# Two RWKV, SSD and mLSTM mixer layers, then an attention block

A Trainium2 kernel in Tile, and a series of changes to it. Each change is traced through the code, then its result is given.

Most weights stream from DRAM through `chunk`, which splits each 128 x 1024 piece into an F32R high part and a low remainder, and `mm` forms each product with them from three matmuls into a one-bank "d" tile. Each of the two layers runs a feed-forward half, a mixer stage and a second feed-forward half on the resident tile `x`, and `second` then adds modulated attention, convolution and a gated feed-forward. In the mixer stage `weave` interleaves the tracing of projections with generator functions such as `rwkv`, choosing by estimated clocks and named events. `rwkv` inverts triangular 64-token blocks by merging 16-wide blocks in two levels, then carries a state over four chunks. Order between engines comes from tracked tile dependencies, and tags with a fixed number of slots bound the live tiles.

## The inputs

The reference program's inputs, by name, type and shape:

~~~text
x: float32 [1, 256, 1024]
ffn1_norm: float32 [2, 1024]
ffn1_w_gate_up: float32 [2, 1024, 5632]
ffn1_w_down: float32 [2, 2816, 1024]
mix_norm: float32 [2, 1024]
w_in: float32 [2, 1024, 5144]
ssd_conv_w: float32 [2, 4, 1280]
ssd_conv_b: float32 [2, 1280]
ssd_dt_bias: float32 [2, 16]
ssd_a_log: float32 [2, 16]
ssd_d: float32 [2, 16]
ssd_norm: float32 [2, 1024]
mlstm_conv_w: float32 [2, 4, 512]
mlstm_conv_b: float32 [2, 512]
mlstm_wq: float32 [2, 4, 128, 128]
mlstm_wk: float32 [2, 4, 128, 128]
mlstm_wv: float32 [2, 4, 128, 128]
mlstm_gate_bias: float32 [2, 8]
mlstm_norm: float32 [2, 512]
rwkv_shift_mu: float32 [2, 1792]
rwkv_w0: float32 [2, 512]
rwkv_w_up: float32 [2, 64, 512]
rwkv_a0: float32 [2, 512]
rwkv_a_up: float32 [2, 64, 512]
rwkv_g_up: float32 [2, 128, 512]
rwkv_k_k: float32 [2, 512]
rwkv_k_a: float32 [2, 512]
rwkv_r_k: float32 [2, 8, 64]
rwkv_ln_w: float32 [2, 512]
rwkv_ln_b: float32 [2, 512]
w_out: float32 [2, 2048, 1024]
ffn2_norm: float32 [2, 1024]
ffn2_w_gate_up: float32 [2, 1024, 5632]
ffn2_w_down: float32 [2, 2816, 1024]
final_norm: float32 [1024]
c_2: float32 [1, 1024]
w_ada_2: float32 [1, 1024, 6144]
b_ada_2: float32 [1, 6144]
g_mix_2: float32 [1, 1024]
w_in_2: float32 [1, 1024, 3072]
conv_w_2: float32 [1, 3, 512]
conv_b_2: float32 [1, 512]
g_attn_out_2: float32 [1, 512]
g_conv_out_2: float32 [1, 512]
w_out_2: float32 [1, 1024, 1024]
g_ffn_2: float32 [1, 1024]
w_up_2: float32 [1, 1024, 5632]
ffn_conv_w_2: float32 [1, 3, 5632]
ffn_conv_b_2: float32 [1, 5632]
w_down_2: float32 [1, 2816, 1024]
g_final_2: float32 [1024]
~~~

## The kernel

This version passes the check below. Parts that the changes do not touch are left out, as marked.

~~~python
import math
import re
from contextlib import ExitStack
import concourse.bass as bass
import concourse.tile as tile
from concourse import mybir
F32 = mybir.dt.float32
F32R = mybir.dt.float32r
I32 = mybir.dt.int32
AF = mybir.ActivationFunctionType
OP = mybir.AluOpType
AX = mybir.AxisListType
PSUM = bass.MemoryType.PSUM
T = 256
D = 1024
DT = D // 128
FF = 2816
FT = FF // 128
LAYERS = 2
EPS = 1e-6
GN_EPS = 64e-5
DECAY = math.exp(-0.5)
NEG = -1e30
RING = 40
DENSE = 0.3
W_OUT = ((("rwkv0", "rwkv1"), (12, 13, 14, 15)), (("ssd",), (0, 1, 2, 3, 4, 5, 6, 7)), (("mlstm",), (8, 9, 10, 11)))
IN_TILES = (["wa", "gl"] + [f"{n}{j}" for n in "krv" for j in (0, 1)] + ["dtg"]
            + [f"{n}{j}" for n in "krv" for j in (2, 3)] + [f"xb{i}" for i in (8, 9, 0, 1, 2, 3, 4, 5, 6, 7)]
            + [f"z{i}" for i in range(8)] + [f"xm{i}" for i in range(4)] + [f"o{i}" for i in range(4)])
IN_INDEX = {n: i for i, n in enumerate(IN_TILES)}
N_BLOCKS = LAYERS * (2 * (2 * FT * DT + FT * DT) + len(IN_TILES) * DT + 16 * DT) \
    + (24 * DT + DT * DT + 2 * FT * DT + FT * DT)
N_CHUNKS = N_BLOCKS // 8
PARAMS = []
# ... lines 35 to 42 left out
PCOL = {}
# ... lines 44 to 47 left out
N_PCOLS = _n
CONSTS = [("ident", 128), ("causal", 128), ("notcausal", 128), ("amask", 256), ("half16", 2), ("low16", 2), ("ident16", 256),
          ("seg64", 256), ("seg128", 256), ("segneg", 256), ("half", 2), ("blk2", 128), ("sign", 1)]
CCOL = {}
# ... lines 52 to 55 left out
N_CCOLS = _n
def _program(tc, a, order, dbg=None):
# ... lines 58 to 60 left out
    V, S, G, PE = nc.vector, nc.scalar, nc.gpsimd, nc.tensor
    def pool(name, bufs=1, **kw):
        return es.enter_context(tc.tile_pool(name=name, bufs=bufs, **kw))
    const = pool("const")
    wp = pool("weights")
    act = pool("act")
    ps = pool("psum", 1, space=PSUM)
    dram = pool("dram", 1, space=bass.MemoryType.DRAM)
    x = const.tile([128, DT, T], F32, name="x")
    nc.sync.dma_start(x, a["xT"])
    par = const.tile([128, N_PCOLS], F32, name="par")
    nc.sync.dma_start(par, a["par"])
    cst = const.tile([128, N_CCOLS], F32, name="cst")
    nc.sync.dma_start(cst, a["cst"])
    ones = const.tile([128, 1], F32, name="ones")
    V.memset(ones, 1.0)
    mhalf = const.tile([128, 1], F32, name="mhalf")
    V.memset(mhalf, -0.5)
    def P(name, j=0, n=1):
        c = PCOL[name] + j
        return par[:, c:c + n]
    def C(name, j=0, n=None):
        c = CCOL[name] + j
        return cst[:, c:c + (dict(CONSTS)[name] - j if n is None else n)]
    ident = C("ident")
    chunks = {}
    def chunk(ci):
        if ci in chunks or ci >= N_CHUNKS:
            return
        raw = wp.tile([128, 1024], F32, name="raw", bufs=3)
        nc.sync.dma_start(raw, a["ws"][ci])
        hi = wp.tile([128, 1024], F32R, name="whi", bufs=3)
        lo = wp.tile([128, 1024], F32R, name="wlo", bufs=3)
        S.copy(hi, raw)
        V.tensor_sub(lo, raw, hi.bitcast(F32))
        chunks[ci] = (hi, lo)
    def block(mat, l, k, m):
        i = len(order)
        order.append((mat, l, k, m))
        ci, b = divmod(i, 8)
        for c in range(ci, ci + 3):
            chunk(c)
        hi, lo = chunks[ci]
        if b == 7:
            del chunks[ci - 1 if ci - 1 in chunks else ci]
        return hi[:, b * 128:b * 128 + 128], lo[:, b * 128:b * 128 + 128]
    def mm(p, blk, xh, xl, start, stop):
        h, lo = block(*blk)
        PE.matmul(p, h, xh, start=start, stop=False, skip_group_check=True)
        PE.matmul(p, h, xl, start=False, stop=False, skip_group_check=True)
        PE.matmul(p, lo, xh, start=False, stop=stop, skip_group_check=True)
    def bank():
        return ps.tile([128, 2, T], F32, name="d", bufs=3)
    def dense(p, mat, l, m, K, xs, k0=0):
        for k in range(K):
            mm(p, (mat, l, k0 + k, m), xs[0][:, k], xs[1][:, k], k == 0, k == K - 1)
    def dense2(mat, l, ms, K, xs, late=False):
        p = bank()
        if not late:
            for i, m in enumerate(ms):
                dense(p[:, i], mat, l, m, K, xs)
            return p
        for i, m in enumerate(ms):
            for k in range(K - 1):
                mm(p[:, i], (mat, l, k, m), xs[0][:, k], xs[1][:, k], i == 0 and k == 0, False)
        for i, m in enumerate(ms):
            mm(p[:, i], (mat, l, K - 1, m), xs[0][:, K - 1], xs[1][:, K - 1], False, True)
        return p
    def split(src, hi, lo):
        S.copy(hi, src)
        V.tensor_sub(lo, src, hi.bitcast(F32))
    def mps(shape=(128, 512), tag="m"):
        return ps.tile(list(shape), F32, name=tag, bufs=4 if tag == "m" else 1)
    def rsqrt(dst, m, n):
        G.tensor_tensor(dst, m, mhalf.to_broadcast([128, n]), op=OP.pow)
    def stat_rstd(accs, width, eps, chain=False):
        n = len(accs)
        p = mps(tag="st")
        for i, q in enumerate(accs):
            for t in range(2):
# ... lines 141 to 143 left out
        m = act.tile([128, 2, 4], F32, name="stm", bufs=2)
        def root(c0, c1):
            rsqrt(m[:, 1, c0:c1], m[:, 0, c0:c1], c1 - c0)
# ... lines 147 to 160 left out
        for i in range(n):
# ... lines 162 to 165 left out
            rb = act.tile([128, T], F32, name="rb", bufs=2)
# ... lines 167 to 169 left out
    def big(dtype=F32R):
        return act.tile([128, DT, T], dtype, name="big", bufs=4)
    def pair():
        return big(), big()
    def tmp():
        return act.tile([128, 2, T], F32, name="tmp", bufs=2)
    def new_acc():
        return act.tile([128, 2, T], F32, name="acc", bufs=2)
    def add_square(acc, js, src, gain=None):
        u = js[0] % 2
        a = acc[:, u:u + len(js)]
        sq = a if js[0] < 2 else tmp()[:, :len(js)]
        if gain:
            for i, j in enumerate(js):
                S.activation(sq[:, i], src[:, i], AF.Square, scale=P(gain, j))
        else:
            S.activation(sq, src, AF.Square)
        if js[0] >= 2:
            V.tensor_add(a, a, sq)
    OUTS = ((0, 1), (2, 3), (4, 5), (6,), (7,))
    def cut(t, js):
        return t[:, js[0]:js[-1] + 1]
    def prep(js, acc, xg=None, gain=None):
        add_square(acc, js, cut(x, js))
        if gain:
            for j in js:
                S.activation(xg[0][:, j], x[:, j], AF.Copy, scale=P(gain, j))
            for j in js:
                V.scalar_tensor_tensor(xg[1][:, j], x[:, j], P(gain, j), xg[0][:, j].bitcast(F32),
                                       op0=OP.mult, op1=OP.subtract)
    def normalize(rb, gain):
        xn = pair()
        for j in range(0, DT, 2):
            n = tmp()
            for i in (j, j + 1):
                V.scalar_tensor_tensor(n[:, i - j], x[:, i], P(gain, i), rb, op0=OP.mult, op1=OP.mult)
            split(n, xn[0][:, j:j + 2], xn[1][:, j:j + 2])
        return xn
    def ffn(l, which, acc, xg, next_gain):
        with tc.tile_pool(name=f"ffn{which}{l}", bufs=1) as fp:
            gu, dn = f"ffn{which}_w_gate_up", f"ffn{which}_w_down"
            rb, = stat_rstd([acc], D, EPS)
            xn = normalize(rb, f"ffn{which}_norm{l}")
            hh = fp.tile([128, FT, T], F32R, name="hh")
            hl = fp.tile([128, FT, T], F32R, name="hl")
            for t in range(FT):
                p = dense2(gu, l, (t, FT + t), DT, xg if t < 2 else xn, late=(t == 0))
                s = fp.tile([128, T], F32, name="s", bufs=2)
                h = fp.tile([128, T], F32, name="h", bufs=2)
                if t < 2:
                    g2 = fp.tile([128, T], F32, name="g2", bufs=2)
                    V.tensor_mul(g2, p[:, 0], rb)
                    S.activation(s, g2, AF.Silu)
                    V.tensor_mul(s, s, rb)
                else:
                    S.activation(s, p[:, 0], AF.Silu)
                V.tensor_mul(h, s, p[:, 1])
                split(h, hh[:, t], hl[:, t])
                if (l, which) == (LAYERS - 1, 2):
                    if t < 16:
                        ada_load(t)
                        ada(t)
                    else:
                        ada_load(t)
            if (l, which) == (LAYERS - 1, 2):
                ada_load(22)
                ada_load(23)
            last = (l, which) == (LAYERS - 1, 2)
            acc = new_acc()
            xg = new_acc() if last else pair()
            for js in OUTS:
                p = dense2(dn, l, js, FT, (hh, hl))[:, :len(js)]
                V.scalar_tensor_tensor(cut(x, js), p, 0.5, cut(x, js), op0=OP.mult, op1=OP.add)
                if last:
                    add_square(acc, js, cut(x, js))
                    add_square(xg, js, cut(x, js), "final_norm")
                else:
                    prep(js, acc, xg, next_gain)
        return acc, xg
    def conv_silu(p, raw, dst, w, b, js, taps):
        for i, j in enumerate(js):
            S.activation(dst[:, i], p[:, i], AF.Identity, bias=P(b, j), scale=P(w, j * taps + taps - 1))
        S.copy(raw, p)
        for i, j in enumerate(js):
            for k in range(taps - 2, -1, -1):
                d = taps - 1 - k
                V.scalar_tensor_tensor(dst[:, i, d:], raw[:, i, :T - d], P(w, j * taps + k), dst[:, i, d:],
                                       op0=OP.mult, op1=OP.add)
        S.activation(dst, dst, AF.Silu)
    def bc(ap, shape):
        return ap.to_broadcast(shape)
    def mixers(l, acc, xg):
        mx = ExitStack()
        mp = mx.enter_context(tc.tile_pool(name=f"mix{l}", bufs=1))
        def ring(*shape, dtype=F32):
            return mp.tile(list(shape), dtype, name="w2", bufs=RING)
        def weight(i):
            w = ring(128, 512)
            nc.sync.dma_start(w, a["small"][l, i])
            return w
        nka = mp.tile([128, 4], F32, name="nka")
        V.tensor_scalar(nka, P(f"k_a{l}", 0, 4), -1.0, None, op0=OP.mult)
        omm = mp.tile([128, 14], F32, name="omm")
        V.tensor_scalar(omm, P(f"mu{l}", 0, 14), -1.0, 1.0, op0=OP.mult, op1=OP.add)
        def shifted(src, dst, j):
            for i in range(2):
                S.activation(dst[:, i], src[:, i], AF.Copy, scale=omm[:, j + i:j + i + 1])
            raw = src
            if src.space == PSUM:
                raw = ring(128, 2, T)
                S.copy(raw, src)
            for i in range(2):
                V.scalar_tensor_tensor(dst[:, i, 1:], raw[:, i, :T - 1], P(f"mu{l}", j + i), dst[:, i, 1:],
                                       op0=OP.mult, op1=OP.add)
        def first(js, late):
            p = dense2("w_in", l, js, DT, xg, late)
            n = ring(128, 2, T)
            V.tensor_mul(n, p, bc(rb.unsqueeze(1), [128, 2, T]))
            return n
        rb, = stat_rstd([acc], D, EPS)
        xn = normalize(rb, f"mix_norm{l}")
        wagl = mp.tile([128, 2, T], F32, name="wagl")
        b = {"wagl": wagl, "wup": weight(0), "gup": weight(1), "nka": nka}
        shifted(first((0, 1), True), wagl, 12)
        S.activation(wagl[0:64, 0], wagl[0:64, 0], AF.Tanh)
        S.activation(wagl[:, 1], wagl[:, 1], AF.Sigmoid)
        def w_in(name):
            kind, i = re.match(r"([a-z]+)(\d*)", name).groups()
            m = IN_INDEX[name]
            if kind == "dtg":
                p = bank()[:, 0]
                dense(p, "w_in", l, m, DT, xn)
                b["dg"] = ring(128, 2, T)[:, 0]
                S.activation(b["dg"], p, AF.Identity, bias=P(f"dtg_b{l}"))
                return
            i = int(i)
            js = (i, i + 1)
            p = first((m, m + 1), False) if name == "k0" else dense2("w_in", l, (m, m + 1), DT, xn)
            if kind in ("r", "k", "v"):
                b[name] = ring(128, 2, T)
                shifted(p, b[name], {"r": 0, "k": 4, "v": 8}[kind] + i)
            elif kind == "xm":
                b["xm", i // 2], b["xc", i // 2] = ring(128, 2, T), ring(128, 2, T)
                conv_silu(p, b["xm", i // 2], b["xc", i // 2], f"xm_w{l}", f"xm_b{l}", js, 4)
            elif kind == "o":
                b["so", i // 2] = ring(128, 2, T)
                S.activation(b["so", i // 2], p, AF.Sigmoid)
            elif kind == "z":
                if i == 0:
                    b["sz"] = big(F32)
                S.activation(b["sz"][:, i:i + 2], p, AF.Silu)
            else:
                if i == 8:
                    b["xs"] = big(F32)
                    b["bcT"] = ring(128, 2, T)
                dst = cut(b["xs"], js) if i < 8 else b["bcT"]
                conv_silu(p, ring(128, 2, T), dst, f"xb_w{l}", f"xb_b{l}", js, 4)
        nxt = []
        def w_out(js, ks, last):
            p = bank()[:, :len(js)]
            for u, j in enumerate(js):
                for i, k in enumerate(ks):
                    hi, lo = b["y", k]
                    mm(p[:, u], ("w_out", l, k, j), hi, lo, i == 0, i == len(ks) - 1)
            V.tensor_add(cut(x, js), cut(x, js), p)
            if last:
                if js[0] == 0:
                    nxt.extend((new_acc(), pair()))
                prep(js, *nxt, f"ffn2_norm{l}")
# ... lines 339 to 348 left out
    def weave(work, gens):
        done, now = {}, 0.0
        chains = [[0.0, g, None] for g in gens]
        work = list(work)
        while work or chains:
            free = [c for c in chains if c[2] is None or c[2] in done]
            c = min(free, key=lambda c: max(c[0], done.get(c[2], 0.0))) if free else None
            if c:
                c[0] = max(c[0], done.get(c[2], 0.0))
            ready = work and all(n in done for n in work[0][1])
            if c and (not ready or c[0] <= now):
                c[2] = None
                try:
                    r = next(c[1])
                except StopIteration as e:
                    chains.remove(c)
                    done[e.value] = c[0]
                    continue
                if isinstance(r, str):
                    c[2] = r
                else:
                    c[0] += r
            else:
                name, need, cost, fn = work.pop(0)
                now = max([now] + [done[n] for n in need])
                fn()
                now += cost
                if name:
                    done[name] = now
    def rwkv(l, hf, mp, ring, b):
        hp = (2 * hf, 2 * hf + 1)
        wagl, wu, gu = b["wagl"], b["wup"], b["gup"]
        if hf:
            yield "v0"
        def two(name):
            return P(f"{name}{l}", 2 * hf, 2)
        sg, aa = ring(128, 2, T), ring(128, 2, T)
        pd, pa = mps(), mps()
        for j, h in enumerate(hp):
            PE.matmul(pd[:, j * T:(j + 1) * T], wu[0:64, h * 128:(h + 1) * 128], wagl[0:64, 0], start=True, stop=True)
            PE.matmul(pa[:, j * T:(j + 1) * T], wu[64:128, h * 128:(h + 1) * 128], wagl[64:128, 0], start=True, stop=True)
        for j, h in enumerate(hp):
            S.activation(sg[:, j], pd[:, j * T:(j + 1) * T], AF.Sigmoid, bias=P(f"w0{l}", h))
# ... lines 392 to 397 left out
        pinv, pex = lc, sg
        S.activation(pin, lc, AF.Exp, scale=-DECAY)
        S.activation(pinv, lc, AF.Exp, scale=DECAY)
        S.activation(pex, sg, AF.Exp, scale=-DECAY)
        pc = mp.tile([128, 2, 4], F32, name="pc", bufs=2)
        V.tensor_copy(pc, pin[:, :, 63:T:64])
# ... lines 404 to 415 left out
        st = mp.tile([128, 2, 8], F32, name="kkst", bufs=2)
# ... lines 417 to 438 left out
        def slot(t, same):
            v = t.rearrange("p (g e) s i -> p g (e s) i", e=2)
            return v[:, :, 0:4:3, :] if same else v[:, :, 1:3, :]
        def c64(t):
            return t.rearrange("p (m e i) -> p m e i", m=2, e=2)
        for j in range(2):
            V.tensor_mul(slot(bk[j], True), c64(k2[:, j]), c64(pinv[:, j]))
            V.tensor_mul(slot(bk[j], False), c64(aa[:, j]), c64(pinv[:, j]))
            V.tensor_mul(slot(qk[j], True), c64(r2[:, j]), c64(pin[:, j]))
            V.tensor_mul(slot(qk[j], False), c64(kk[:, j]), c64(pex[:, j]))
            yield 1.5
        am = mp.tile([128, 4, 4, 128], F32, name="am", bufs=2)
        for j in range(2):
            pp = [mps(), mps()]
            for c in range(4):
                for e in range(2):
                    lo = slice(e * 64, e * 64 + 64)
                    PE.matmul(pp[e][:, c * 128:c * 128 + 128], bk[j][lo, c].rearrange("p s i -> p (s i)"),
                              qk[j][lo, c].rearrange("p s i -> p (s i)"), start=True, stop=True)
            for e in range(2):
                V.tensor_mul(am[:, 2 * j + e].rearrange("p (m e) i -> p m (e i)", e=2),
                             pp[e].rearrange("p (m i) -> p m i", m=2), bc(C("amask").unsqueeze(1), [128, 2, 256]))
            yield 2.0
        UH = (slice(64, 128), slice(0, 64))
        KKS = (1, 0)
        grp = [slice(32 * i, 32 * i + 32) for i in range(4)]
        ex, et, sub, cols = ring(128, 16, 2, 16), ring(128, 16, 2, 16), ring(128, 2, 16, 16), []
        G.memset(ex, 0.0)
        msk = C("half16")
        amv = am.rearrange("p h (m e) (s i) -> p (h m) e s i", e=2, s=2)
        for i, g in enumerate(grp):
            e = 1 - i // 2
            src = amv[g, :, e, KKS[e], 32 * (i % 2):32 * (i % 2) + 32].rearrange("p s (b i) -> p s b i", b=2)
            V.tensor_mul(ex[g, :, :, 0:8].rearrange("p i b s -> p s b i"), src,
                         bc(msk[g].unsqueeze(1).unsqueeze(3), [32, 8, 2, 16]))
        V.transpose(et.rearrange("p i b s -> p (i b s)"), ex.rearrange("p i b s -> p (i b s)"))
        N, X = sub[:, 0], sub[:, 1]
        V.tensor_add(N, et[:, :, 0], et[:, :, 1])
        G.tensor_copy(X, C("ident16").rearrange("p (i j) -> p i j", i=16))
        yield 3.0
        rk = sq
        V.tensor_mul(rk, r2, k2)
        rki = mp.tile([128, 2, 2], F32, name="rki", bufs=2)
        for j, h in enumerate(hp):
# ... lines 483 to 488 left out
        bon = mp.tile([128, 8], F32, name="bon", bufs=2)
# ... lines 490 to 493 left out
        for c in range(3):
# ... lines 495 to 498 left out
            yield 1.0
        yield f"v{2 * hf}"
        v2 = b[f"v{2 * hf}"]
        uv = [ring(128, 2, 4, 64) for _ in range(2)]
        p = mps()
# ... lines 504 to 506 left out
        vb = ring(128, 8, 64)
        V.tensor_mul(vb, p.rearrange("p (g i) -> p g i", g=8), bc(bon.unsqueeze(2), [128, 8, 64]))
        for m in range(2):
            pv = p[:, m * 256:m * 256 + 256].rearrange("p (h i) -> p h i", h=4)
            S.copy(uv[m][0:64, 0], pv[0:64])
            S.copy(uv[m][64:128, 1], pv[64:128])
        yield 1.0
        tmp = mp.tile([128, 64], F32, name="tmp16", bufs=2)
        for j in range(15):
            sh = [128, 15 - j, j + 1]
            tv = tmp[:, :sh[1] * sh[2]].rearrange("p (i c) -> p i c", i=sh[1])
            V.tensor_mul(tv, bc(N[:, j + 1:, j:j + 1], sh), bc(X[:, j:j + 1, 0:j + 1], sh))
            V.tensor_sub(X[:, j + 1:, 0:j + 1], X[:, j + 1:, 0:j + 1], tv)
            if j % 3 == 2:
                yield 1.5
        Tm, TT = ring(128, 8, 64), ring(128, 8, 64)
        for dst, xv in ((Tm, X.rearrange("p i c -> p c i")), (TT, X)):
            G.memset(dst, 0.0)
            for h in range(2):
                S.activation(ex[:, :, h], xv, AF.Copy, scale=msk[:, h:h + 1])
            V.transpose(et.rearrange("p i b s -> p (i b s)"), ex.rearrange("p i b s -> p (i b s)"))
            for i, g in enumerate(grp):
                o = 32 * (i % 2)
                S.copy(dst[g, :, o:o + 32].rearrange("p s (b c) -> p s b c", b=2),
                       et[g, :, :, 0:8].rearrange("p c b s -> p s b c"))
            yield 2.0
        def abT(h, m, e):
            return am[UH[e], h, 2 * m + e, KKS[e] * 64:KKS[e] * 64 + 64]
        def g8(t):
            return t.rearrange("p (g i) -> p g i", g=8)
        for lev in range(2):
            Z = ring(128, 8, 64)
            G.memset(Z, 0.0)
            pz = mps()
            for g in range(8):
                for e in range(2):
                    PE.matmul(pz[UH[e], g * 64:g * 64 + 64], abT(g // 2, g % 2, e), Tm[UH[e], g], start=True, stop=True)
            yield 1.5
            if lev == 0:
                for u in range(2):
                    S.activation(Z[:, :, 32 * u:32 * u + 16], g8(pz)[:, :, 32 * u:32 * u + 16], AF.Copy,
                                 scale=C("low16", u, 1))
            else:
                for g in (grp[1], grp[3]):
                    S.copy(Z[g, :, 0:32], g8(pz)[g, :, 0:32])
            px, pt = mps() if lev < 1 else None, mps()
            for g in range(8):
                for e in range(2):
# ... lines 555 to 558 left out
            if lev < 1:
                V.tensor_sub(Tm, Tm, g8(px))
            V.tensor_sub(TT, TT, g8(pt))
            yield 1.0
        yn = ring(128, 2, 4, 64)
        s0 = None
        for c in range(4):
# ... lines 566 to 569 left out
            def h4(t):
                return t[:, w].rearrange("p (h i) -> p h i", h=4)
            x1 = mps()
            if c:
                for j in range(2):
                    PE.matmul(x1[:, j * 128:j * 128 + 128], qk[j][:, c].rearrange("p s i -> p (s i)"), s0[:, j],
                              start=(j == 0), stop=False, skip_group_check=True)
            for h in range(4):
                PE.matmul(x1[uh, h * 64:h * 64 + 64], am[vh, h, c, kks * 64:kks * 64 + 64], uv[m][vh, e, h],
                          start=(c == 0 and h == 0), stop=True, skip_group_check=True)
            R = mp.tile([128, 4, 64], F32, name="R", bufs=2)
            S.copy(R[uh], h4(x1)[uh])
            yield 1.5
            x2 = mps()
            for h in range(4):
                PE.matmul(x2[uh, h * 64:h * 64 + 64], TT[uh, 2 * h + m], R[uh, h], start=True, stop=True)
            S.activation(uv[m][uh, e], h4(x2)[uh], AF.Copy, scale=-1.0)
            yield 1.5
            if c < 3:
                x3 = mps()
                for j in range(2):
                    PE.matmul(x3[:, j * 128:j * 128 + 128], bkn[c][:, j],
                              uv[m][:, e, 2 * j:2 * j + 2].rearrange("p h i -> p (h i)"), start=True, stop=True)
                sn = mp.tile([128, 2, 128], F32, name="S", bufs=2)
                x3v = x3[:, :256].rearrange("p (h i) -> p h i", h=2)
                if c:
                    V.tensor_add(sn, s0, x3v)
                    x3v = sn
                for j in range(2):
                    V.scalar_tensor_tensor(sn[:, j], x3v[:, j], pc[:, j, c:c + 1], C("blk2"), op0=OP.mult, op1=OP.mult)
                s0 = sn
                yield 1.5
            for h in range(4):
                PE.matmul(x1[vh, h * 64:h * 64 + 64], am[:, h, c, rs * 64:rs * 64 + 64], uv[m][:, e, h],
                          start=(c == 0 and h == 0), stop=True, skip_group_check=True)
            S.copy(yn[vh, m], h4(x1)[vh])
        yield 1.0
        yv = yn.rearrange("p m h i -> p (m h) i")
        lst = mp.tile([128, 4, 8], F32, name="lst", bufs=2)
        V.tensor_reduce(lst[:, 0], yv, AX.X, OP.add)
        V.tensor_scalar(lst[:, 0], lst[:, 0], 1.0 / 64, None, op0=OP.mult)
        V.tensor_tensor(yv, yv, bc(lst[:, 0].unsqueeze(2), [128, 8, 64]), op=OP.subtract)
        ysq = ring(128, 8, 64)
        S.activation(ysq, yv, AF.Square)
# ... lines 614 to 637 left out
    def publish(b, k, o, ring):
        yh, yl = ring(128, 2, T, dtype=F32R), ring(128, 2, T, dtype=F32R)
        split(o, yh, yl)
        for j in range(2):
            b["y", k + j] = yh[:, j], yl[:, j]
    def gates(l, mp, ring, b):
# ... lines 644 to 663 left out
        na = mp.tile([16, 1], F32, name="na")
# ... lines 665 to 683 left out
        nat = mp.tile([128, 2, 128], F32, name="nat")
# ... lines 685 to 688 left out
        da = dram.tile([16, T], F32, name="da", bufs=2)
        dw = dram.tile([4, T + 1], F32, name="dw", bufs=2)
# ... lines 691 to 695 left out
    def mlstm(l, mp, ring, weight, b):
# ... lines 697 to 702 left out
        we0 = mp.tile([128, 4], F32, name="we0")
# ... lines 704 to 708 left out
        ISQ = 128 ** -0.5
# ... lines 710 to 733 left out
        we = mp.tile([128, 4], F32, name="we")
# ... lines 735 to 750 left out
        emt = mp.tile([128, 2, 4], F32, name="emt")
# ... lines 752 to 755 left out
        cn = mp.tile([128, 4], F32, name="cn")
# ... lines 757 to 795 left out
        den = mp.tile([128, 4, 8], F32, name="den")
# ... lines 797 to 824 left out
    def ssd(l, mp, ring, b):
# ... lines 826 to 837 left out
        bn = mp.tile([128, 128], F32, name="bn")
# ... lines 839 to 844 left out
        dte = mp.tile([128, 16], F32, name="dte")
        aend = mp.tile([128, 16], F32, name="aend")
# ... lines 847 to 931 left out
    sc = const.tile([128, DT], F32, name="sc")
    mod = const.tile([128, 48], F32, name="mod")
    ada_ps, ada_w = {}, {}
    def ada_load(unit):
        if unit == 0:
            S.activation(sc, P("c", 0, 8), AF.Silu)
        w = ada_w[unit] = ada_w["pool"].tile([128, 4, T], F32, name="ada", bufs=8)
        nc.sync.dma_start(w, a["ada"][unit])
    def ada(unit):
# ... lines 941 to 949 left out
        row = ada_w["pool"].tile([128, T], F32, name="row")
# ... lines 951 to 954 left out
        V.tensor_tensor(mod[:, g * 8:g * 8 + 8].rearrange("p (q i) -> p q i", q=4),
                        p[:, :T].rearrange("p (i q r) -> p q i r", i=2, q=4)[:, :, :, 0],
                        P("b_ada", g * 8, 8).rearrange("p (q i) -> p q i", q=4), op=OP.add)
    def modulate(rb, gain, shift):
        xn = pair()
        for j in range(DT):
            n = tmp()[:, 0]
            V.scalar_tensor_tensor(n, x[:, j], gain[:, j:j + 1], rb, op0=OP.mult, op1=OP.mult)
            S.activation(xn[0][:, j], n, AF.Identity, bias=shift[:, j:j + 1])
            V.scalar_tensor_tensor(xn[1][:, j], n, shift[:, j:j + 1], xn[0][:, j].bitcast(F32),
                                   op0=OP.add, op1=OP.subtract)
        return xn
    def taps3(p, dst, raw, w, b, js):
        for i, j in enumerate(js):
            S.activation(dst[:, i], p[:, i], AF.Identity, bias=P(b, j), scale=P(w, 3 * j + 2))
        if raw is not p:
            S.copy(raw, p)
        for i, j in enumerate(js):
            for k in (1, 0):
                d = 2 - k
                V.scalar_tensor_tensor(dst[:, i, d:], raw[:, i, :T - d], P(w, 3 * j + k), dst[:, i, d:],
                                       op0=OP.mult, op1=OP.add)
    def second(acc, acc2):
        a1 = const.tile([128, 2, DT], F32, name="a1")
        V.scalar_tensor_tensor(a1[:, 0], mod[:, 8:16], 1.0, P("g_mix", 0, 8), op0=OP.add, op1=OP.mult)
        V.tensor_mul(a1[:, 0], a1[:, 0], P("final_norm", 0, 8))
        rb, rb2 = stat_rstd([acc, acc2], D, EPS, chain=True)
        for u in range(16, 24):
            ada(u)
        with tc.tile_pool(name="attn", bufs=1) as mp:
            xn = modulate(rb2, a1[:, 0], mod[:, 0:8])
            for j in range(DT):
                V.scalar_tensor_tensor(x[:, j], x[:, j], P("final_norm", j), rb, op0=OP.mult, op1=OP.mult)
            dbg("x1", x)
            ab = mp.tile([128, 8, 384], F32, name="ab")
            nc.sync.dma_start(ab, a["abias"])
            mixed = [[mp.tile([128, 4, T], F32R, name=f"m{h}{i}") for h in "hl"] for i in range(2)]
            at, cv = (mp.tile([128, 4, T], F32, name=n) for n in ("at", "cv"))
            accs = [new_acc(), new_acc()]
            def proj(*ms):
                return dense2("w_in_2", 0, ms, DT, xn)
            vs = {}
            for i in range(4):
                qk = mp.tile([128, 2, T], F32, name="qk", bufs=2)
                S.copy(qk, proj(i, 4 + i))
                qT, kT = qk[:, 0], qk[:, 1]
                if i % 2 == 0:
                    vt = mp.tile([128, 2, T], F32, name="vt", bufs=2)
                    S.copy(vt, proj(8 + i, 9 + i))
                vT = vt[:, i % 2]
                pv = mps()
                for t in range(2):
                    PE.transpose(pv[:, t * 128:t * 128 + 128], vT[:, t * 128:t * 128 + 128], ident)
                vn = mp.tile([128, 2, 128], F32, name="vn", bufs=2)
                S.copy(vn, pv[:, :T].rearrange("p (t i) -> p t i", t=2))
                po = mps((128, T))
                for e in range(2):
# ... lines 1012 to 1016 left out
                    s = mp.tile([128, 384], F32, name="s", bufs=2)
                    V.scalar_tensor_tensor(s, p[:, :384], 64 ** -0.5, ab[:, h], op0=OP.mult, op1=OP.add)
                    st = mp.tile([128, 3, 2], F32, name="ast", bufs=2)
                    for t, cs in enumerate((slice(0, 128), slice(128, 384))):
                        V.tensor_reduce(st[:, 0, t:t + 1], s[:, cs], AX.X, OP.max, negate=True)
                        S.activation(s[:, cs], s[:, cs], AF.Exp, bias=st[:, 0, t:t + 1], accum_out=st[:, 1, t:t + 1])
                    V.reciprocal(st[:, 2], st[:, 1])
                    for t, cs in enumerate((slice(0, 128), slice(128, 384))):
                        V.tensor_scalar(s[:, cs], s[:, cs], st[:, 2, t:t + 1], None, op0=OP.mult)
# ... lines 1026 to 1028 left out
                    sT = mp.tile([128, 384], F32, name="sT", bufs=2)
# ... lines 1030 to 1039 left out
            for i in (0, 2):
                js = (i, i + 1)
                raw = mp.tile([128, 2, T], F32, name="raw", bufs=2)
# ... lines 1043 to 1049 left out
            def mixed_norm(i):
                rb, = stat_rstd([accs[i]], 512, EPS)
                hi, lo = mixed[i]
                src = (at, cv)[i]
                for j in range(4):
                    V.scalar_tensor_tensor(src[:, j], src[:, j], P("g_mixed", 4 * i + j), rb, op0=OP.mult, op1=OP.mult)
                dbg(f"mixed{i}", src)
                for j in (0, 2):
                    split(src[:, j:j + 2], hi[:, j:j + 2], lo[:, j:j + 2])
            def half(p, js, i, first, last):
                for u, j in enumerate(js):
                    for k in range(4):
                        mm(p[:, u], ("w_out_2", 0, 4 * i + k, j), mixed[i][0][:, k], mixed[i][1][:, k],
                           first and u == 0 and k == 0, last and k == 3)
# ... lines 1064 to 1071 left out
            for i, js in enumerate(OUTS):
                if i >= 3:
                    pp.append(bank())
                    half(pp[i], js, 0, True, False)
                half(pp[i], js, 1, False, True)
                for u, j in enumerate(js):
                    V.scalar_tensor_tensor(x[:, j], pp[i][:, u], mod[:, 16 + j:17 + j], x[:, j],
                                           op0=OP.mult, op1=OP.add)
                prep(js, acc)
        dbg("xd", x)
        with tc.tile_pool(name="ffn_2", bufs=1) as fp:
            V.scalar_tensor_tensor(a1[:, 1], mod[:, 32:40], 1.0, P("g_ffn", 0, 8), op0=OP.add, op1=OP.mult)
            rb, = stat_rstd([acc], D, EPS)
            for u in range(40, 48):
                ada(u)
            xn = modulate(rb, a1[:, 1], mod[:, 24:32])
            hh = fp.tile([128, FT, T], F32R, name="hh")
            hl = fp.tile([128, FT, T], F32R, name="hl")
            for t in range(FT):
                p = dense2("w_up_2", 0, (t, FT + t), DT, xn)
                vg = fp.tile([128, 2, T], F32, name="up", bufs=2)
                taps3(p, vg, fp.tile([128, 2, T], F32, name="raw", bufs=2), "up_w", "up_b", (t, FT + t))
                S.activation(vg[:, 1], vg[:, 1], AF.Silu)
                V.tensor_mul(vg[:, 0], vg[:, 0], vg[:, 1])
                split(vg[:, 0], hh[:, t], hl[:, t])
            acc = new_acc()
            for js in OUTS:
                p = dense2("w_down_2", 0, js, FT, (hh, hl))
                for u, j in enumerate(js):
                    V.scalar_tensor_tensor(x[:, j], p[:, u], mod[:, 40 + j:41 + j], x[:, j], op0=OP.mult, op1=OP.add)
                prep(js, acc)
        rb, = stat_rstd([acc], D, EPS)
        o = big(F32)
        for j in range(DT):
            V.scalar_tensor_tensor(o[:, j], x[:, j], P("g_final", j), rb, op0=OP.mult, op1=OP.mult)
            if j % 2:
                nc.sync.dma_start(a["out"][:, j - 1:j + 1], o[:, j - 1:j + 1])
    acc, xg = new_acc(), pair()
    for j in range(0, DT, 2):
        prep((j, j + 1), acc, xg, "ffn1_norm0")
    for l in range(LAYERS):
        acc, xg = ffn(l, 1, acc, xg, f"mix_norm{l}")
        dbg(f"xa{l}", x)
        acc, xg = mixers(l, acc, xg)
        dbg(f"xb{l}", x)
        if l == LAYERS - 1:
            ada_w["pool"] = pool("ada")
        acc, xg = ffn(l, 2, acc, xg, f"ffn1_norm{l + 1}" if l + 1 < LAYERS else None)
        dbg(f"xc{l}", x)
    second(acc, xg)
    es.close()
def _consts():
# ... lines 1124 to 1135 left out
    c["seg64"] = np.tile((tt % 64 != 0).astype(float), (128, 1))
    c["seg128"] = np.tile((tt % 128 != 0).astype(float), (128, 1))
    c["segneg"] = np.tile(np.where(tt % 128 == 0, NEG, 0.0), (128, 1))
# ... lines 1139 to 1141 left out
    c["ident16"] = np.tile(np.eye(16).reshape(1, 256), (128, 1))
# ... lines 1143 to 1145 left out
def _alibi():
    import numpy as np
    i = np.arange(128)
    out = np.empty((128, 8, 384), np.float32)
    for h in range(8):
        slope = np.float32(2.0) ** np.float32(-(h + 1))
        for t, (c, w) in enumerate(((0, 128), (128, 256))):
            dist = (t * 128 + i[:, None] - np.arange(w)[None, :]).astype(np.float32)
            out[:, h, c:c + w] = np.where(dist >= 0, -slope * dist, np.float32(NEG))
    return out
def _cols(v):
    return v.reshape(-1, 128).T
# ... lines 1158 to 1240 left out
_SHAPES = {
# ... lines 1242 to 1244 left out
def kernel(**inputs):
# ... lines 1246 to 1250 left out
    aps = {n: nc.dram_tensor(n, s, F32, kind="ExternalInput").ap() for n, s in _SHAPES.items()}
    aps["out"] = nc.dram_tensor("out", (128, DT, T), F32, kind="ExternalOutput").ap()
# ... lines 1253 to 1259 left out
~~~

## The check

Each version is built for the chip and then run in the instruction-level simulator with its race detector on. The run must end, and the outputs must be finite and agree with the reference within bounds. A version can fail by a data race (a PSUM bank conflict among them), a semaphore race, a deadlock, NaN or inf, wrong values, a read of memory that it has not written, or a refusal by the build. The simulator fills memory that was never written with NaN and refuses most reads of bytes that still belong to an earlier tile. Tile gives a tile its slot at its first write; tiles of one tag take their slots in the order in which the code first writes them, while other ready work may be reordered; a deadlock over slots is found when the kernel is built.

## Change 1, to the kernel above

~~~diff
--- before.py
+++ after.py
@@ -114,18 +114,22 @@
     def dense(p, mat, l, m, K, xs, k0=0):
         for k in range(K):
             mm(p, (mat, l, k0 + k, m), xs[0][:, k], xs[1][:, k], k == 0, k == K - 1)
-    def dense2(mat, l, ms, K, xs, late=False):
+    def dense2(mat, l, ms, K, xs):
         p = bank()
-        if not late:
+        for i, m in enumerate(ms):
+            dense(p[:, i], mat, l, m, K, xs)
+        return p
+    def group(mat, l, ms, K, xs, lead):
+        pp = [bank(), bank()]
+        def step(i, m, k):
+            mm(pp[i // 2][:, i % 2], (mat, l, k, m), xs[0][:, k], xs[1][:, k], k == 0 and i % 2 == 0, k == K - 1)
+        for i, m in enumerate(ms):
+            for k in range(lead):
+                step(i, m, k)
+        for k in range(lead, K):
             for i, m in enumerate(ms):
-                dense(p[:, i], mat, l, m, K, xs)
-            return p
-        for i, m in enumerate(ms):
-            for k in range(K - 1):
-                mm(p[:, i], (mat, l, k, m), xs[0][:, k], xs[1][:, k], i == 0 and k == 0, False)
-        for i, m in enumerate(ms):
-            mm(p[:, i], (mat, l, K - 1, m), xs[0][:, K - 1], xs[1][:, K - 1], False, True)
-        return p
+                step(i, m, k)
+        return pp
     def split(src, hi, lo):
         S.copy(hi, src)
         V.tensor_sub(lo, src, hi.bitcast(F32))
@@ -189,14 +193,16 @@
     OUTS = ((0, 1), (2, 3), (4, 5), (6,), (7,))
     def cut(t, js):
         return t[:, js[0]:js[-1] + 1]
+    def gained(js, xg, gain):
+        for j in js:
+            S.activation(xg[0][:, j], x[:, j], AF.Copy, scale=P(gain, j))
+        for j in js:
+            V.scalar_tensor_tensor(xg[1][:, j], x[:, j], P(gain, j), xg[0][:, j].bitcast(F32),
+                                   op0=OP.mult, op1=OP.subtract)
     def prep(js, acc, xg=None, gain=None):
         add_square(acc, js, cut(x, js))
         if gain:
-            for j in js:
-                S.activation(xg[0][:, j], x[:, j], AF.Copy, scale=P(gain, j))
-            for j in js:
-                V.scalar_tensor_tensor(xg[1][:, j], x[:, j], P(gain, j), xg[0][:, j].bitcast(F32),
-                                       op0=OP.mult, op1=OP.subtract)
+            gained(js, xg, gain)
     def normalize(rb, gain):
         xn = pair()
         for j in range(0, DT, 2):
@@ -213,7 +219,9 @@
             hh = fp.tile([128, FT, T], F32R, name="hh")
             hl = fp.tile([128, FT, T], F32R, name="hl")
             for t in range(FT):
-                p = dense2(gu, l, (t, FT + t), DT, xg if t < 2 else xn, late=(t == 0))
+                if t in (0, 2):
+                    pp = group(gu, l, (t, FT + t, t + 1, FT + t + 1), DT, xn if t else xg, 2 if t else 6)
+                p = pp[t % 2] if t < 4 else dense2(gu, l, (t, FT + t), DT, xn)
                 s = fp.tile([128, T], F32, name="s", bufs=2)
                 h = fp.tile([128, T], F32, name="h", bufs=2)
                 if t < 2:
@@ -281,8 +289,7 @@
             for i in range(2):
                 V.scalar_tensor_tensor(dst[:, i, 1:], raw[:, i, :T - 1], P(f"mu{l}", j + i), dst[:, i, 1:],
                                        op0=OP.mult, op1=OP.add)
-        def first(js, late):
-            p = dense2("w_in", l, js, DT, xg, late)
+        def scaled(p):
             n = ring(128, 2, T)
             V.tensor_mul(n, p, bc(rb.unsqueeze(1), [128, 2, T]))
             return n
@@ -290,7 +297,9 @@
         xn = normalize(rb, f"mix_norm{l}")
         wagl = mp.tile([128, 2, T], F32, name="wagl")
         b = {"wagl": wagl, "wup": weight(0), "gup": weight(1), "nka": nka}
-        shifted(first((0, 1), True), wagl, 12)
+        pre = {}
+        p, pre["k0"] = group("w_in", l, (0, 1, 2, 3), DT, xg, 6)
+        shifted(scaled(p), wagl, 12)
         S.activation(wagl[0:64, 0], wagl[0:64, 0], AF.Tanh)
         S.activation(wagl[:, 1], wagl[:, 1], AF.Sigmoid)
         def w_in(name):
@@ -304,7 +313,11 @@
                 return
             i = int(i)
             js = (i, i + 1)
-            p = first((m, m + 1), False) if name == "k0" else dense2("w_in", l, (m, m + 1), DT, xn)
+            if name == "r0":
+                pre["r0"], pre["v0"] = group("w_in", l, (m, m + 1, m + 2, m + 3), DT, xn, 2)
+            p = pre[name] if name in pre else dense2("w_in", l, (m, m + 1), DT, xn)
+            if name == "k0":
+                p = scaled(p)
             if kind in ("r", "k", "v"):
                 b[name] = ring(128, 2, T)
                 shifted(p, b[name], {"r": 0, "k": 4, "v": 8}[kind] + i)
@@ -993,14 +1006,14 @@
             accs = [new_acc(), new_acc()]
             def proj(*ms):
                 return dense2("w_in_2", 0, ms, DT, xn)
-            vs = {}
+            pre = group("w_in_2", 0, (0, 4, 8, 9), DT, xn, 0)
             for i in range(4):
                 qk = mp.tile([128, 2, T], F32, name="qk", bufs=2)
-                S.copy(qk, proj(i, 4 + i))
+                S.copy(qk, proj(i, 4 + i) if i else pre[0])
                 qT, kT = qk[:, 0], qk[:, 1]
                 if i % 2 == 0:
                     vt = mp.tile([128, 2, T], F32, name="vt", bufs=2)
-                    S.copy(vt, proj(8 + i, 9 + i))
+                    S.copy(vt, proj(8 + i, 9 + i) if i else pre[1])
                 vT = vt[:, i % 2]
                 pv = mps()
                 for t in range(2):
@@ -1088,7 +1101,9 @@
             hh = fp.tile([128, FT, T], F32R, name="hh")
             hl = fp.tile([128, FT, T], F32R, name="hl")
             for t in range(FT):
-                p = dense2("w_up_2", 0, (t, FT + t), DT, xn)
+                if t == 0:
+                    pp = group("w_up_2", 0, (0, FT, 1, FT + 1), DT, xn, 0)
+                p = pp[t] if t < 2 else dense2("w_up_2", 0, (t, FT + t), DT, xn)
                 vg = fp.tile([128, 2, T], F32, name="up", bufs=2)
                 taps3(p, vg, fp.tile([128, 2, T], F32, name="raw", bufs=2), "up_w", "up_b", (t, FT + t))
                 S.activation(vg[:, 1], vg[:, 1], AF.Silu)
@@ -1108,7 +1123,14 @@
                 nc.sync.dma_start(a["out"][:, j - 1:j + 1], o[:, j - 1:j + 1])
     acc, xg = new_acc(), pair()
     for j in range(0, DT, 2):
-        prep((j, j + 1), acc, xg, "ffn1_norm0")
+        nc.sync.dma_start(x[:, j:j + 2], a["xT"][:, j:j + 2])
+        if j < 4:
+            chunk(j // 2)
+    nc.sync.dma_start(cst, a["cst"])
+    for j in range(0, DT, 2):
+        gained((j, j + 1), xg, "ffn1_norm0")
+    for j in range(0, DT, 2):
+        add_square(acc, (j, j + 1), x[:, j:j + 2])
     for l in range(LAYERS):
         acc, xg = ffn(l, 1, acc, xg, f"mix_norm{l}")
         dbg(f"xa{l}", x)
~~~

The change adds `group`, which accumulates four output tiles into two `bank()` tiles with interleaved k steps, replaces the `late` path, and adds piecewise loads of `x` and a second load of `cst`. Two things are to be checked: whether one `start` per bank lets both halves of each bank accumulate correctly, and whether the three "d" slots suffice while `pre["k0"]` and `pre["v0"]` await their readers.

A `bank()` tile is `[128, 2, T]` in F32, 512 values per partition, one 2 KiB bank. In `step` the start flag is `k == 0 and i % 2 == 0`, so only `i` 0 and `i` 2 raise it, once per bank, and `mm` gives it to the first of its three matmuls. For `lead` 0, 2 and 6, `i` 0 at `k` 0 precedes `i` 1 on the same tile, and tracked same-bank accesses keep that order. The Trainium skill's page on PSUM states that `first_mm` clears the bits of the whole bank and that a later matmul overwrites where the bit is clear. So `i` 1 overwrites its 256 columns once, then adds, and no second clear hits `i` 0.

`scaled(p)` reads the first bank at once, leaving `pre["k0"]` parked. The group for "r0" takes two banks, three in all even with "k0" unread. `shifted` reads the "r0" bank in the same call. At most two banks stay parked, and the third slot circulates, since `w_in` and `w_out` write their own bank's readers before returning.

The repeated loads of `x` and `cst` rewrite equal data ahead of `gained`.

Verdict: it passes the check.

Result: the version passed the check.

## Change 2, to the kernel above

~~~diff
--- before.py
+++ after.py
@@ -543,9 +543,8 @@
                     PE.matmul(pz[UH[e], g * 64:g * 64 + 64], abT(g // 2, g % 2, e), Tm[UH[e], g], start=True, stop=True)
             yield 1.5
             if lev == 0:
-                for u in range(2):
-                    S.activation(Z[:, :, 32 * u:32 * u + 16], g8(pz)[:, :, 32 * u:32 * u + 16], AF.Copy,
-                                 scale=C("low16", u, 1))
+                S.activation(Z.rearrange("p g (u i) -> p g u i", u=4)[:, :, 0:4:2],
+                             g8(pz).rearrange("p g (u i) -> p g u i", u=4)[:, :, 0:4:2], AF.Copy, scale=msk[:, 1:2])
             else:
                 for g in (grp[1], grp[3]):
                     S.copy(Z[g, :, 0:32], g8(pz)[g, :, 0:32])
~~~

The change replaces the two masked copies into `Z` at `lev == 0` with one strided activation scaled by `msk[:, 1:2]`. Two things are to be checked: whether the strided views cover the same columns of `Z` and `pz` as before, the rest of `Z` staying zero, and whether column 1 of `half16` keeps, for each column group, the same rows as that group's own `low16` column.

`g8(pz)` is 8 groups of 64 columns, and `(u i)` with `u=4` cuts each into four runs of 16. The slice `0:4:2` takes runs 0 and 2, columns 0 to 15 and 32 to 47, which are the old `32 * u:32 * u + 16`. `G.memset(Z, 0.0)` still precedes, so the other columns stay zero. The views agree.

The mask `msk[g]` multiplies `ex` alike in all four 32-row groups, with `b` choosing one of two 16-column runs, to keep diagonal 16 x 16 blocks. Column 1 of `half16` therefore keeps rows 16 to 31 of every group, rows 48 to 63 among them. Level 0 needs only the block below the diagonal inside each 32: rows 16 to 31 for columns 0 to 15, and rows 48 to 63 for columns 32 to 47. That is why `low16` has one column per `u`.

With a single scale, `Z` also receives rows 48 to 63 of columns 0 to 15, later tokens against earlier ones, which are nonzero. Level 1 copies rows 32 to 63 of columns 0 to 31 complete, so that block enters at both levels. `TT` is no longer the inverse, and `x2` carries the error into `uv` and the output.

Verdict: it gives wrong values.

Result: the version gave wrong values.

~~~text
output 0 (1, 256, 1024): relative error 9.661e-02 (under 2e-2 is asked for); farthest at (0, 131, 125): 16.721221923828125 for 31.26110076904297
~~~

## Change 3, on top of change 1

~~~diff
--- before.py
+++ after.py
@@ -67,11 +67,9 @@
     ps = pool("psum", 1, space=PSUM)
     dram = pool("dram", 1, space=bass.MemoryType.DRAM)
     x = const.tile([128, DT, T], F32, name="x")
-    nc.sync.dma_start(x, a["xT"])
     par = const.tile([128, N_PCOLS], F32, name="par")
+    cst = const.tile([128, N_CCOLS], F32, name="cst")
     nc.sync.dma_start(par, a["par"])
-    cst = const.tile([128, N_CCOLS], F32, name="cst")
-    nc.sync.dma_start(cst, a["cst"])
     ones = const.tile([128, 1], F32, name="ones")
     V.memset(ones, 1.0)
     mhalf = const.tile([128, 1], F32, name="mhalf")
~~~

The change removes the whole-tile loads of `x` and `cst` at the top of `_program`, leaving the piecewise `x` loads and the `cst` load near its end. Two things are to be checked: whether the four loads of `x[:, j:j + 2]` write every column that `gained` and `add_square` read, and whether no instruction that reads `cst` is written ahead of its remaining load.

`DT` is 1024 // 128 = 8, and the load loop runs `j` over 0, 2, 4 and 6. Each pass writes `x[:, j:j + 2]`, so the four transfers write columns 0 to 7, all of `x`. The loops that call `gained` and `add_square` stand after the last transfer and read the same column pairs. The Trainium skill's page on DMA says that only the full semaphore count shows that data has landed; each read waits on the tracked write of its columns, so queue order is not relied on. Every column is written before it is read.

`C` returns a slice of `cst`, so `ident = C("ident")` issues nothing. Ahead of the remaining `cst` load the program writes two memsets, the `par` load, the `x` loads, and `chunk(0)` and `chunk(1)`, which touch only `raw`, `hi` and `lo`. The two chunks take two of three free slots per tag, so the `cst` load is not held behind a wait.

`gained` calls `P`, which reads `par`, still loaded at the top. The bodies that call `C` or read `ident`, such as `rwkv`, run only from the layer loop and from `second`, both below the load. No reader of `cst` precedes its write.

Verdict: it passes the check.

Result: the version passed the check.

## Change 4, on top of change 3

~~~diff
--- before.py
+++ after.py
@@ -22,6 +22,7 @@
 DECAY = math.exp(-0.5)
 NEG = -1e30
 RING = 40
+WARM = 3
 DENSE = 0.3
 W_OUT = ((("rwkv0", "rwkv1"), (12, 13, 14, 15)), (("ssd",), (0, 1, 2, 3, 4, 5, 6, 7)), (("mlstm",), (8, 9, 10, 11)))
 IN_TILES = (["wa", "gl"] + [f"{n}{j}" for n in "krv" for j in (0, 1)] + ["dtg"]
@@ -74,6 +75,11 @@
     V.memset(ones, 1.0)
     mhalf = const.tile([128, 1], F32, name="mhalf")
     V.memset(mhalf, -0.5)
+    warm = act.tile([128, 512], F32, name="tmp", bufs=2)
+    V.memset(warm, 0.0)
+    p = ps.tile([128, 512], F32, name="st")
+    for _ in range(WARM):
+        PE.matmul(p, warm[:, 0:128], warm, start=True, stop=True)
     def P(name, j=0, n=1):
         c = PCOL[name] + j
         return par[:, c:c + n]
@@ -1124,6 +1130,7 @@
         nc.sync.dma_start(x[:, j:j + 2], a["xT"][:, j:j + 2])
         if j < 4:
             chunk(j // 2)
+    chunk(2)
     nc.sync.dma_start(cst, a["cst"])
     for j in range(0, DT, 2):
         gained((j, j + 1), xg, "ffn1_norm0")
~~~

The change adds three matmuls on a zeroed tile at the start, using the "tmp" and "st" tags, and requests `chunk(2)` before the `cst` load. Two things are to be checked: whether `warm` and `p` give back their slots to the later "tmp" and "st" tiles, and whether the three slots each of `raw`, `whi` and `wlo` hold the first three chunks until `block` uses them.

`warm` has 512 F32 columns, the 2 KiB per partition of a `tmp()` tile, and shares that tag's two slots. `V.memset(warm, 0.0)` fills all 512 before the matmuls read them. `p` is `[128, 512]` with tag "st" and one slot, the shape and count of `mps(tag="st")`, so no further PSUM is claimed. The three matmuls depend only on the memset and on each other. A tile's release follows its last access, whether or not anyone reads it, so after the third matmul both slots return. The later "st" tile in `stat_rstd` and the "tmp" tiles of `add_square` wait on nothing that waits on them.

The loop requests `chunk(0)` and `chunk(1)`, and `chunk(2)` takes the third of three slots in `raw`, `whi` and `wlo`, so it puts no slot wait ahead of the `cst` load. `block` finds chunks 0 to 2 present for its first eight calls. Chunk 3 is first asked for at block 8, after the 24 matmuls of chunk 0 have been written. Those matmuls need no later chunk, so chunk 0's slots come free.

Verdict: it passes the check.

Result: the version passed the check.

## Change 5, on top of change 3

~~~diff
--- before.py
+++ after.py
@@ -22,10 +22,11 @@
 DECAY = math.exp(-0.5)
 NEG = -1e30
 RING = 40
+WARM = 3
 DENSE = 0.3
 W_OUT = ((("rwkv0", "rwkv1"), (12, 13, 14, 15)), (("ssd",), (0, 1, 2, 3, 4, 5, 6, 7)), (("mlstm",), (8, 9, 10, 11)))
-IN_TILES = (["wa", "gl"] + [f"{n}{j}" for n in "krv" for j in (0, 1)] + ["dtg"]
-            + [f"{n}{j}" for n in "krv" for j in (2, 3)] + [f"xb{i}" for i in (8, 9, 0, 1, 2, 3, 4, 5, 6, 7)]
+IN_TILES = (["wa", "gl"] + [f"{n}{i}" for n in "kr" for i in range(4)] + [f"v{i}" for i in range(4)] + ["dtg"]
+            + [f"xb{i}" for i in (8, 9, 0, 1, 2, 3, 4, 5, 6, 7)]
             + [f"z{i}" for i in range(8)] + [f"xm{i}" for i in range(4)] + [f"o{i}" for i in range(4)])
 IN_INDEX = {n: i for i, n in enumerate(IN_TILES)}
 N_BLOCKS = LAYERS * (2 * (2 * FT * DT + FT * DT) + len(IN_TILES) * DT + 16 * DT) \
@@ -74,6 +75,11 @@
     V.memset(ones, 1.0)
     mhalf = const.tile([128, 1], F32, name="mhalf")
     V.memset(mhalf, -0.5)
+    warm = act.tile([128, 512], F32, name="tmp", bufs=2)
+    V.memset(warm, 0.0)
+    p = ps.tile([128, 512], F32, name="st")
+    for _ in range(WARM):
+        PE.matmul(p, warm[:, 0:128], warm, start=True, stop=True)
     def P(name, j=0, n=1):
         c = PCOL[name] + j
         return par[:, c:c + n]
@@ -311,8 +317,8 @@
                 return
             i = int(i)
             js = (i, i + 1)
-            if name == "r0":
-                pre["r0"], pre["v0"] = group("w_in", l, (m, m + 1, m + 2, m + 3), DT, xn, 2)
+            if m == 4:
+                pre[name], pre[IN_TILES[6]] = group("w_in", l, (m, m + 1, m + 2, m + 3), DT, xn, 2)
             p = pre[name] if name in pre else dense2("w_in", l, (m, m + 1), DT, xn)
             if name == "k0":
                 p = scaled(p)
@@ -375,7 +381,9 @@
                     chains.remove(c)
                     done[e.value] = c[0]
                     continue
-                if isinstance(r, str):
+                if isinstance(r, tuple):
+                    done[r[1]] = c[0]
+                elif isinstance(r, str):
                     c[2] = r
                 else:
                     c[0] += r
@@ -389,8 +397,6 @@
     def rwkv(l, hf, mp, ring, b):
         hp = (2 * hf, 2 * hf + 1)
         wagl, wu, gu = b["wagl"], b["wup"], b["gup"]
-        if hf:
-            yield "v0"
         def two(name):
             return P(f"{name}{l}", 2 * hf, 2)
         sg, aa = ring(128, 2, T), ring(128, 2, T)
@@ -473,7 +479,9 @@
         UH = (slice(64, 128), slice(0, 64))
         KKS = (1, 0)
         grp = [slice(32 * i, 32 * i + 32) for i in range(4)]
-        ex, et, sub, cols = ring(128, 16, 2, 16), ring(128, 16, 2, 16), ring(128, 2, 16, 16), []
+        ex, et = ring(128, 16, 2, 16), ring(128, 16, 2, 16)
+        if "N" not in b:
+            b["N"], b["X"] = ring(128, 2, 16, 16), ring(128, 2, 16, 16)
         G.memset(ex, 0.0)
         msk = C("half16")
         amv = am.rearrange("p h (m e) (s i) -> p (h m) e s i", e=2, s=2)
@@ -483,8 +491,8 @@
             V.tensor_mul(ex[g, :, :, 0:8].rearrange("p i b s -> p s b i"), src,
                          bc(msk[g].unsqueeze(1).unsqueeze(3), [32, 8, 2, 16]))
         V.transpose(et.rearrange("p i b s -> p (i b s)"), ex.rearrange("p i b s -> p (i b s)"))
-        N, X = sub[:, 0], sub[:, 1]
-        V.tensor_add(N, et[:, :, 0], et[:, :, 1])
+        N, X = b["N"], b["X"][:, hf]
+        V.tensor_add(N[:, hf], et[:, :, 0], et[:, :, 1])
         G.tensor_copy(X, C("ident16").rearrange("p (i j) -> p i j", i=16))
         yield 3.0
         rk = sq
@@ -522,14 +530,21 @@
             S.copy(uv[m][0:64, 0], pv[0:64])
             S.copy(uv[m][64:128, 1], pv[64:128])
         yield 1.0
-        tmp = mp.tile([128, 64], F32, name="tmp16", bufs=2)
-        for j in range(15):
-            sh = [128, 15 - j, j + 1]
-            tv = tmp[:, :sh[1] * sh[2]].rearrange("p (i c) -> p i c", i=sh[1])
-            V.tensor_mul(tv, bc(N[:, j + 1:, j:j + 1], sh), bc(X[:, j:j + 1, 0:j + 1], sh))
-            V.tensor_sub(X[:, j + 1:, 0:j + 1], X[:, j + 1:, 0:j + 1], tv)
-            if j % 3 == 2:
-                yield 1.5
+        yield ("done", f"N{hf}")
+        if hf == 0:
+            yield "inverse"
+        else:
+            yield "N0"
+            tmp = mp.tile([128, 128], F32, name="tmp16", bufs=2)
+            XX = b["X"]
+            for j in range(15):
+                sh = [128, 2, 15 - j, j + 1]
+                tv = tmp[:, :2 * sh[2] * sh[3]].rearrange("p (h i c) -> p h i c", h=2, i=sh[2])
+                V.tensor_mul(tv, bc(N[:, :, j + 1:, j:j + 1], sh), bc(XX[:, :, j:j + 1, 0:j + 1], sh))
+                V.tensor_sub(XX[:, :, j + 1:, 0:j + 1], XX[:, :, j + 1:, 0:j + 1], tv)
+                if j % 5 == 4:
+                    yield 2.0
+            yield ("done", "inverse")
         Tm, TT = ring(128, 8, 64), ring(128, 8, 64)
         for dst, xv in ((Tm, X.rearrange("p i c -> p c i")), (TT, X)):
             G.memset(dst, 0.0)
@@ -1124,6 +1139,7 @@
         nc.sync.dma_start(x[:, j:j + 2], a["xT"][:, j:j + 2])
         if j < 4:
             chunk(j // 2)
+    chunk(2)
     nc.sync.dma_start(cst, a["cst"])
     for j in range(0, DT, 2):
         gained((j, j + 1), xg, "ffn1_norm0")
~~~

The change reorders `IN_TILES`, adds warm-up matmuls and an early `chunk(2)`, drops the second half's "v0" wait, and inverts both `rwkv` halves in one loop. Two things are to be checked: whether that loop follows both halves' writes of `b["N"]` and `b["X"]`, and whether the two slots of tag "S" suffice for the order in which `weave` then writes both halves' state updates.

Each half writes `N[:, hf]` and its `X` copy before `yield ("done", f"N{hf}")`. Half 1 enters the loop after its own writes and after `yield "N0"`, so every access to `XX` is written behind both halves' stores. The widest product is 2 x 8 x 8 = 128 columns, the size of `tmp`. The joint loop holds.

At `yield ("done", "inverse")` `weave` records half 1's clock, and half 0, waiting on "inverse", takes that same value. Both then yield equal costs, and `min` always picks the smaller clock, so the halves advance in turn. Tag "S" has two slots. The chunk 0 states of the two halves are written first, one slot each. Three yields later the leading half, at `c` 1, writes `V.tensor_add(sn, s0, x3v)`, whose `sn` is the tag's third tile.

Its own `s0` holds one slot and is read by that very add, so it cannot be released before it. The other slot holds the other half's `s0`, released only after that half's own add. That add writes the fourth tile, which must follow the third. The third tile waits for either slot, and both wait on it: the circle closes.

Verdict: it deadlocks.

Result: the version deadlocked.

~~~text
DeadlockException: Deadlock detected!
Tile S_4106 (needed by I-4107, InstTensorTensor from kernel.py::622) is waiting for a slot of tag 'S' (without tag= or offset=, a tile's tag is its name) of pool 'mix0' (bufs=2); all of that tag's slots are held by S_3975, S_3981.
Tile d_4828 (needed by I-4835, InstMatmult from kernel.py::113) is waiting for a slot of tag 'd' (without tag= or offset=, a tile's tag is its name) of pool 'psum' (bufs=3); all of that tag's slots are held by d_4438, d_4571, d_4701.
Tile whi_4861 (needed by I-4863, InstTensorCopy from kernel.py::98) is waiting for a slot of tag 'whi' (without tag= or offset=, a tile's tag is its name) of pool 'weights' (bufs=3); all of that tag's slots are held by whi_4704, whi_4734, whi_4831.
[cut]
~~~
